# A change to a kernel

A Trainium2 kernel in Tile. Each change is traced through the code before it is run; then its result is given, and at the end why.

## The inputs

From the reference program:

~~~python
D_MODEL = 2048
BATCH = 1
SEQ = 256
DEPTH = 2
DEC_BATCH = 8
DEC_SEQ = 1
PAST_LEN = 2048
PAGE_SIZE = 128
N_MIXERS = 2
EXPAND = 2
D_INNER = EXPAND * D_MODEL
CONV_WIDTH = 3
GROUP_SIZE = 16
N_GROUPS = D_INNER // GROUP_SIZE
STATE_DIM = 64
SCAN_CHUNK = 128
N_CONV_LAYERS = (DEPTH + 1) // N_MIXERS
N_SSM_LAYERS = DEPTH // N_MIXERS
EPS = 1e-6
kernel_name = "hybrid_shortconv_s5_decode_step"
~~~

The reference program's inputs, by name, type and shape:

~~~text
x_prompt: float32 [1, 256, 2048]
x_sample: float32 [8, 1, 2048]
state_conv: float32 [1, 8, 2, 4096]
state_ssm_re: float32 [1, 8, 256, 64]
state_ssm_im: float32 [1, 8, 256, 64]
conv_norm: float32 [1, 2048]
conv_w_in: float32 [1, 2048, 16384]
conv_w: float32 [1, 3, 4096]
conv_w_out: float32 [1, 4096, 2048]
ssm_norm: float32 [1, 2048]
ssm_w_in: float32 [1, 2048, 8192]
ssm_a_re: float32 [1, 256, 64]
ssm_a_im: float32 [1, 256, 64]
ssm_log_dt: float32 [1, 256]
ssm_b_re: float32 [1, 256, 64, 16]
ssm_b_im: float32 [1, 256, 64, 16]
ssm_c_re: float32 [1, 256, 16, 64]
ssm_c_im: float32 [1, 256, 16, 64]
ssm_d: float32 [1, 4096]
ssm_w_glu: float32 [1, 4096, 4096]
ssm_b_glu: float32 [1, 4096]
ssm_w_out: float32 [1, 4096, 2048]
final_norm: float32 [2048]
~~~

## The kernel

This version passes the check below. Parts that the changes do not touch are left out, as marked.

~~~python
import math
from contextlib import ExitStack
import concourse.bass as bass
import concourse.tile as tile
from concourse import mybir
from concourse.masks import make_identity
from concourse._compat import with_exitstack
F32 = mybir.dt.float32
F32R = mybir.dt.float32r
I32 = mybir.dt.int32
AF = mybir.ActivationFunctionType
ALU = mybir.AluOpType
PSUM = bass.MemoryType.PSUM
DRAM = bass.MemoryType.DRAM
D = 2048
DI = 4096
KD = D // 128
KI = DI // 128
NS = 8
LC = 4
NCH = 64
NP = LC * NCH
T = NP + NS
CB = NCH + NS
G = 256
SD = 64
GS = 16
EPS = 1e-6
GB = 64
SWAP = list(range(16, 32)) + list(range(16))
class Lag:
    def __init__(self, us):
        self.us = us
class Stream:
    def __init__(self):
        self.slots, self.now, self.t = [], 0, 0.0
        self.procs, self.sides, self.hooks = [], [], {}
        self.credit = 0.0
        self.fills, self.extra = [], 0.0
        self.between = []
    def spawn(self, gen, wait):
        self.procs.append([self.now + wait, 0.0, gen])
    def side(self, gen):
        self.sides.append([self.now, gen])
    def at(self, slot, fn, *args):
        self.hooks.setdefault(slot, []).append((fn, args))
    def run_procs(self):
        again = True
        while again:
            again = False
            for p in list(self.procs):
                while p in self.procs and p[0] <= self.now and p[1] <= self.t:
                    try:
                        y = next(p[2])
# ... lines 55 to 58 left out
                    except StopIteration:
                        self.procs.remove(p)
                        again = True
    def fill(self, fn):
        self.fills.append(fn)
    def pop_fill(self):
        if self.fills:
            self.fills.pop(0)()
    def run_sides(self, us):
        us += self.extra
        self.credit = min(self.credit + us, us)
        for p in list(self.sides):
            while p in self.sides and p[0] <= self.now and self.credit > 0:
                try:
                    y = next(p[1])
# ... lines 74 to 79 left out
    def go(self, load, conv_h, conv_l, matmuls, ready, first, budget):
        n, u, fresh = len(self.slots), 0, True
        while u < n or self.procs or self.sides:
            if u < n and fresh:
                load(u + 6)
# ... lines 85 to 93 left out
            self.run_sides(budget(u) if go else 3.0)
            while self.fills:
                self.pop_fill()
            self.now += 1
# ... lines 98 to 108 left out
):
    nc = tc.nc
    PE, V, A, P = nc.tensor, nc.vector, nc.scalar, nc.gpsimd
    mult, add, sub = ALU.mult, ALU.add, ALU.subtract
    wq, mq = nc.sync, nc.sync
    const = ctx.enter_context(tc.tile_pool(name="const", bufs=1))
    dram = ctx.enter_context(tc.tile_pool(name="dram", bufs=1, space=DRAM))
    psm = ctx.enter_context(tc.tile_pool(name="psm", bufs=4, space=PSUM))
    pss = ctx.enter_context(tc.tile_pool(name="pss", bufs=2, space=PSUM))
    ident = const.tile([128, 128], F32, name="ident")
    make_identity(nc, ident)
    ones = const.tile([128, 128], F32, name="ones")
    P.memset(ones, 1.0)
    vecs = const.tile([128, 80], F32, name="vecs")
    g_conv, g_ssm, g_fin, bglu = vecs[:, 0:16], vecs[:, 16:32], vecs[:, 32:48], vecs[:, 48:80]
    Rn = const.tile([128, T], F32, name="Rn")
    acc = const.tile([128, T], F32, name="acc")
    lam4 = const.tile([128, 2, G], F32, name="lam4")
    gmask = const.tile([128, 2], F32, name="gmask")
    lam1 = const.tile([128, 2, G], F32, name="lam1")
    x_d = dram.tile([KD, 128, T], F32, name="x_d")
    x1_d = dram.tile([KD, 128, T], F32, name="x1_d")
    z_d = dram.tile([KI, 128, T], F32, name="z_d")
    u_d = dram.tile([KI, 128, T], F32, name="u_d")
    y_d = dram.tile([KI, 128, T], F32, name="y_d")
    vt_d = dram.tile([KI, 128, 4, 128], F32, name="vt_d")
    yt_d = dram.tile([KI, 128, 8, LC, GS], F32, name="yt_d")
    tt_d = dram.tile([KI, 128, 4, 64], F32, name="tt_d")
    bp_d = dram.tile([128, G, GS], F32, name="bp_d")
    cp_d = dram.tile([128, G, GS], F32, name="cp_d")
    h0_d = dram.tile([128, NS, G], F32, name="h0_d")
    wraw = ctx.enter_context(tc.tile_pool(name="wraw", bufs=3))
    wsp = ctx.enter_context(tc.tile_pool(name="wsp", bufs=4))
    s0p = ctx.enter_context(tc.tile_pool(name="s0p", bufs=1))
    s0 = s0p.tile([128, KI, T], F32R, name="s0")
# ... lines 144 to 146 left out
    def load_raw(i, parts=1, between=lambda: None):
        if i < len(run.slots) and run.slots[i]["m"] == 0:
            s = run.slots[i]
            raw = wraw.tile([128, 8, 256], F32, name="raw")
            w, kq, c0 = s["w"], s["kq"], s["c0"]
            src = w[kq * 1024:(kq + 1) * 1024, c0:c0 + 256].rearrange("(k p) n -> p k n", p=128)
            for m in range(parts):
                cols = slice(m * 256 // parts, (m + 1) * 256 // parts)
                wq.dma_start(raw[:, :, cols], src[:, :, cols])
                if m == 0:
                    between()
            raws[i] = raws[i + 1] = raw
    def conv_h(i):
        if i < len(run.slots):
            m = run.slots[i]["m"]
            whs[i] = wsp.tile([128, 8, 128], F32R, name="wh")
            A.activation(whs[i], raws[i][:, :, m * 128:(m + 1) * 128], AF.Copy)
    def conv_l(i):
        if i < len(run.slots):
            m = run.slots[i]["m"]
            wls[i] = wsp.tile([128, 8, 128], F32R, name="wl", bufs=3)
            parts = 2 if n_ssm <= i < n_glu else 1
            for p in range(parts):
                k = slice(p * 8 // parts, (p + 1) * 8 // parts)
                run.fill(lambda k=k: V.tensor_tensor(wls[i][:, k], raws[i][:, k, m * 128:(m + 1) * 128], whs[i][:, k], op=sub))
            if parts == 1:
                run.pop_fill()
    live = [0]
    def evacuate(gen, main):
        yield from gen
        live[0] -= main
    def ready(s):
        return (s["kq"] > 0 or live[0] < 4 or "ps" in s["group"]) and s.get("ready", lambda: True)()
    def matmuls(i):
        s = run.slots[i]
        g = s["group"]
        kq, nkq, m, H, L = s["kq"], s["nkq"], s["m"], s["H"], s["L"]
        if kq == 0:
            live[0] += "ps" not in g
            g["acc"][m] = (psm if "ps" not in g else pss).tile([128, 512], F32, name=g.get("ps", "acc_ps"))
        ps = g["acc"][m][:, :T]
        wh, wl = whs.pop(i), wls.pop(i)
        for k in range(8):
            kt = kq * 8 + k
            first, last = kt == 0, kt == nkq * 8 - 1
            PE.matmul(ps, wh[:, k, :], H(kt), start=first, stop=False)
            PE.matmul(ps, wh[:, k, :], L(kt), start=False, stop=False)
            if i > 1:
                PE.matmul(ps, wl[:, k, :], H(kt), start=False, stop=last)
            if run.between and k % 2 == 0:
                run.between.pop(0)()
        if i <= 1:
            for k in range(8):
                PE.matmul(ps, wl[:, k, :], H(k), start=False, stop=False)
                if run.between and k % 2 == 0:
                    run.between.pop(0)()
            while i == 1 and run.between:
                run.between.pop(0)()
        if kq == nkq - 1:
            spawn(evacuate(g["done"](2 * g["pair"] + m, ps), "ps" not in g), 1)
    def group(w, c0, pair, nkq, H, L, done, kqs=None, g=None, ready=None):
        g = g or dict(acc={}, done=done, pair=pair)
        for kq in (range(nkq) if kqs is None else kqs):
            for m in range(2):
                s = dict(w=w, kq=kq, c0=c0, m=m, nkq=nkq, H=H, L=L, group=g)
                if ready is not None:
                    s["ready"] = lambda kq=kq: ready(kq)
                run.slots.append(s)
        return g
    def split(x_ap, H, L, scale=None):
        if scale is None:
            A.activation(H, x_ap, AF.Copy)
            V.tensor_tensor(L, x_ap, H, op=sub)
        else:
            A.activation(H, x_ap, AF.Copy, scale=scale)
            V.scalar_tensor_tensor(L, x_ap, scale, H, op0=mult, op1=sub)
    def rstd_from(pool, ssum, out, names):
        p, n = out.shape
        v, r, t = (pool.tile([p, n], F32, name=i) for i in names)
        V.tensor_scalar(v, ssum, 1.0 / D, EPS, op0=mult, op1=add)
        A.activation(t, v, AF.Sqrt)
        V.reciprocal(r, t)
        V.tensor_tensor(t, r, r, op=mult)
        V.tensor_tensor(t, t, v, op=mult)
        V.tensor_scalar(t, t, -0.5, 1.5, op0=mult, op1=add)
        V.tensor_tensor(out, r, t, op=mult)
    def rstd_bcast(pool):
        ps = pss.tile([128, 512], F32, name="ps_a")
        PE.matmul(ps[:, :T], ones, acc, start=True, stop=True)
        rstd_from(pool, ps[:, :T], Rn, ("t1", "cv", "zr"))
    def square_into(pool, x_ap, first):
        if first:
            A.activation(acc, x_ap, AF.Square)
        else:
            sq = pool.tile([128, T], F32, name="zr")
            A.activation(sq, x_ap, AF.Square)
            V.tensor_tensor(acc, acc, sq, op=add)
    xgH, xgL = (lambda kt: s0[:, kt, :]), (lambda kt: s0[:, KD + kt, :])
    conv_ctx = ExitStack()
    enter = lambda name, bufs: conv_ctx.enter_context(tc.tile_pool(name=name, bufs=bufs))
    cc = enter("convc", 1)
    cw = cc.tile([128, 96], F32, name="cw")
    R2 = cc.tile([128, T], F32, name="R2")
    ncp = cc.tile([128, 2, KI], F32, name="ncp")
    nus = cc.tile([128, NS, KI], F32, name="nus")
    cs = cc.tile([128, KI, NS], F32, name="cs")
    wk = enter("convwk", 2)
    st_p = tc.tile_pool(name="start", bufs=1)
    sp = st_p.__enter__()
    xin = [sp.tile([128, D], F32, name=f"xin{i}") for i in range(2)]
    xsm = sp.tile([NS, D], F32, name="xsm")
    xT = sp.tile([128, KD, T], F32, name="xT")
    vr = sp.tile([16, 128], F32, name="vr")
    vr2 = sp.tile([64, 128], F32, name="vr2")
    cr = sp.tile([96, 128], F32, name="cr")
    scn = sp.tile([128, 4, 128], F32, name="scn")
    ss0 = sp.tile([128, 3], F32, name="ss0")
    P.memset(ss0, 1.0)
    vec_rows = lambda g: (g.rearrange("o d -> (o d)") if len(g.shape) == 2 else g).rearrange("(k p) -> k p", p=128)
    def load_x(a, b):
        cols = slice(a * 128, b * 128)
        for h in range(2):
            wq.dma_start(xin[h][:, cols], x_prompt[0, h * 128:(h + 1) * 128, cols])
    copies = []
    def x_tile(kt):
        ps = pss.tile([128, 512], F32, name="ps_a" if kt % 2 else "ps_b")
        ks = slice(kt * 128, (kt + 1) * 128)
        for h in range(2):
            out = ps[:, :NP].rearrange("p (s c) -> p c s", s=LC)[:, h * 32:(h + 1) * 32, :]
            PE.transpose(out, xin[h][:, ks], ident)
        PE.transpose(ps[:, 256:T], xsm[:, ks], ident[:NS, :NS])
        A.activation(xgH(kt), ps[:, :T], AF.Copy, scale=g_conv[:, kt:kt + 1])
        if copies:
            A.activation(*copies.pop(), AF.Copy)
        V.scalar_tensor_tensor(xgL(kt), ps[:, :T], g_conv[:, kt:kt + 1], xgH(kt), op0=mult, op1=sub)
        if kt % 2:
            copies.append((xT[:, kt, :], ps[:, :T]))
        else:
            V.tensor_copy(xT[:, kt, :], ps[:, :T])
    epoch = [0]
    def start_rest():
        A.activation(*copies.pop(), AF.Copy)
        wq.dma_start(vr2[0:16], vec_rows(ssm_norm))
        wq.dma_start(vr2[16:32], vec_rows(final_norm))
        wq.dma_start(vr2[32:64], b_glu.rearrange("o (k p) -> (o k) p", p=128))
        wq.dma_start(cr, conv_w.rearrange("o r (k p) -> (o r k) p", p=128))
        for jh in range(8):
            mq.dma_start(scn[jh * 16:jh * 16 + 16].rearrange("p j n -> p (j n)"),
                         state_conv.rearrange("o b r d -> (o b r) d")[:, jh * 512:(jh + 1) * 512])
        for h in range(2):
            junk = sp.tile([128, D], F32, name="junk")
            A.activation(junk, xin[h], AF.Square, accum_out=ss0[:, h:h + 1])
            yield 1
        junk = sp.tile([128, D], F32, name="junk")
        A.activation(junk[:NS], xsm, AF.Square, accum_out=ss0[:NS, 2:3])
        yield 1
        r3 = sp.tile([128, 3], F32, name="r3")
        rstd_from(sp, ss0, r3, ("n0", "n1", "n2"))
        dg = sp.tile([128, 2, 128], F32, name="dg")
        dgs = sp.tile([NS, NS], F32, name="dgs")
        for h in range(2):
            V.tensor_scalar(dg[:, h], ident, r3[:, h:h + 1], None, op0=mult)
        V.tensor_scalar(dgs, ident[:NS, :NS], r3[:NS, 2:3], None, op0=mult)
        yield 1
        ps = pss.tile([128, 512], F32, name="ps_a")
        for h in range(2):
            out = ps[:, :NP].rearrange("p (s c) -> p c s", s=LC)[:, h * 32:(h + 1) * 32, :]
            PE.matmul(out, ones, dg[:, h], start=True, stop=True)
        PE.matmul(ps[:, 256:T], ones[:NS, :], dgs, start=True, stop=True)
        ps2 = pss.tile([128, 512], F32, name="ps_b")
        PE.transpose(ps2[:, :96], cr, ident[:96, :96])
        PE.transpose(ps2[:, 96:160], vr2, ident[:64, :64])
        A.activation(Rn, ps[:, :T], AF.Copy)
        V.tensor_tensor(R2, Rn, Rn, op=mult)
        V.tensor_copy(cw, ps2[:, :96])
        V.tensor_copy(vecs[:, 16:80], ps2[:, 96:160])
        epoch[0] = 1
        yield 1
        mq.dma_start(ncv_sample[0, :, 0, :], state_conv[0, :, 1, :])
        for kt in range(KD):
            mq.dma_start(x_d[kt], xT[:, kt, :])
        ps = pss.tile([128, 512], F32, name="ps_b")
        for jl in range(4):
            PE.transpose(ps[:, jl * 128:(jl + 1) * 128], scn[:, jl, :], ident)
        yield 1
        sv = ps.rearrange("p (jl jh b r) -> p jh jl b r", jl=4, jh=8, r=2)
        by_tile = lambda t: t.rearrange("p (jh jl) -> p jh jl", jl=4)[:, :, :, None].to_broadcast([128, 8, 4, NS])
        cst = sp.tile([128, KI, NS], F32, name="cst")
        split_j = lambda t: t.rearrange("p (jh jl) b -> p jh jl b", jl=4)
        V.tensor_tensor(split_j(cs), sv[:, :, :, :, 0], by_tile(cw[:, 0:32]), op=mult)
        V.tensor_tensor(split_j(cst), sv[:, :, :, :, 1], by_tile(cw[:, 32:64]), op=mult)
        V.tensor_tensor(cs, cs, cst, op=add)
        st_p.__exit__(None, None, None)
        second_stage()
    yHL = [None, None]
    tabs = {}
    def second_stage():
        hla = enter("hla", 1)
        yHL[0] = [hla.tile([128, 16, T], F32R, name=f"ya{i}") for i in range(2)]
        tb = enter("tab", 1)
        tabs["lam"] = tb.tile([128, 2, 4, G], F32, name="lamT")
        tabs["F"] = tb.tile([128, 2, 4, G], F32, name="Ft")
        tabs["dcol"] = tb.tile([128, 128], F32, name="dcol")
        tabs["msk"] = tb.tile([128, LC], F32, name="msk")
        tabs["eye"] = tb.tile([128, LC, GS], F32, name="eye")
        pre_p = tc.tile_pool(name="pre", bufs=1)
        pr = pre_p.__enter__()
        left = [2]
        def finish(gen):
            yield from gen
            left[0] -= 1
            if left[0] == 0:
                pre_p.__exit__(None, None, None)
                hlb = enter("hlb", 1)
                yHL[1] = [hlb.tile([128, 16, T], F32R, name=f"yb{i}") for i in range(2)]
                side(table_chunks(enter("chunk", 1)))
        side(finish(tables(pr)))
        side(finish(state_layout(pr)))
    def tables(pr):
        lamT, Ft, dcol, msk, eye = (tabs[k] for k in ("lam", "F", "dcol", "msk", "eye"))
        nt = lambda name: pr.tile([128, 2, SD], F32, name=name)
        ar, ai = nt("ar"), nt("ai")
        mq.dma_start(ar, a_re[0].rearrange("(a g) p -> g a p", a=2))
        mq.dma_start(ai, a_im[0].rearrange("(a g) p -> g a p", a=2))
        ld = pr.tile([128, 2], F32, name="ld")
        ldr = pr.tile([2, 128], F32, name="ldr")
        mq.dma_start(ldr, log_dt.rearrange("o (a g) -> (o a) g", a=2))
        dr = pr.tile([128, 2, GS], F32, name="dr")
        mq.dma_start(dr, d_skip.rearrange("o (j gl h) -> (o j) gl h", gl=2, h=GS))
        ev = ident.rearrange("p (a s h) -> p a s h", a=2, h=GS)
        P.tensor_copy(eye, ev[:, 0])
        yield 2
        V.tensor_tensor(eye, eye, ev[:, 1], op=add)
        V.tensor_reduce(msk, eye, axis=mybir.AxisListType.X, op=add)
        gm = pr.tile([128, 2, LC], F32, name="gm")
        V.tensor_reduce(gm, ident.rearrange("p (s g h) -> p g s h", s=LC, g=2), axis=mybir.AxisListType.X, op=add)
        V.tensor_reduce(gmask, gm, axis=mybir.AxisListType.X, op=add)
        drr = pr.tile([128, 2, LC, GS], F32, name="drr")
        P.tensor_copy(drr, dr[:, :, None, :].to_broadcast([128, 2, LC, GS]))
        ps = pss.tile([128, 512], F32, name="ps_a")
        PE.transpose(ps[:, :2], ldr, ident[:2, :2])
        yield 1
        V.tensor_copy(ld, ps[:, :2])
        ps = pss.tile([128, 512], F32, name="ps_a")
        PE.transpose(ps[:, :128], drr.rearrange("j a s h -> j (a s h)"), ident)
        yield 1
        V.tensor_copy(dcol, ps[:, :128])
        M = 12582912.0
        def exp_(out, x, shape, tag):
            k, r, q = (pr.tile(shape, F32, name=f"e{tag}{i}") for i in range(3))
            ki = pr.tile(shape, I32, name=f"e{tag}i")
            c1 = C_T if shape[-1] > 2 else C_S
            V.tensor_scalar(k, x, 1.4426950408889634, M, op0=mult, op1=add)
            V.tensor_scalar(k, k, M, None, op0=sub)
            V.tensor_scalar(k, k, -126.0, 127.0, op0=ALU.max, op1=ALU.min)
            yield 3 * c1
            V.scalar_tensor_tensor(r, k, -0.693359375, x, op0=mult, op1=add)
            V.scalar_tensor_tensor(r, k, 2.12194440e-4, r, op0=mult, op1=add)
            V.tensor_scalar(q, r, 1.0 / 5040, None, op0=mult)
            yield 3 * c1
            for c in (1.0 / 720, 1.0 / 120, 1.0 / 24, 1.0 / 6, 0.5, 1.0):
                V.scalar_tensor_tensor(q, q, c, r, op0=add, op1=mult)
                yield c1
            V.tensor_scalar(k, k, 127.0, 8388608.0, op0=add, op1=mult)
            V.tensor_copy(ki, k)
            V.scalar_tensor_tensor(out, q, 1.0, ki.bitcast(F32), op0=add, op1=mult)
            yield 3 * c1
        dt = pr.tile([128, 2], F32, name="dt")
        yield from exp_(dt, ld, [128, 2], "d")
        zr, zi = nt("zr"), nt("zi")
        dtb = dt[:, :, None].to_broadcast([128, 2, SD])
        V.tensor_tensor(zr, ar, dtb, op=mult)
        V.tensor_tensor(zi, ai, dtb, op=mult)
        yield 2.00 * C_T
        er = nt("er")
        yield from exp_(er, zr, [128, 2, SD], "z")
        n, r, r2, sn, co, sg = nt("n"), nt("r"), nt("r2"), nt("sn"), nt("co"), nt("sg")
        V.tensor_scalar(n, zi, 1.0 / math.pi, M, op0=mult, op1=add)
        V.tensor_scalar(n, n, M, None, op0=sub)
        V.scalar_tensor_tensor(r, n, -3.140625, zi, op0=mult, op1=add)
        V.scalar_tensor_tensor(r, n, -9.67502593994140625e-4, r, op0=mult, op1=add)
        V.scalar_tensor_tensor(r, n, -1.509957990978376432e-7, r, op0=mult, op1=add)
        yield 5.00 * C_T
        V.tensor_scalar(sg, n, 0.5, M, op0=mult, op1=add)
        V.tensor_scalar(sg, sg, M, -2.0, op0=sub, op1=mult)
        V.tensor_tensor(sg, sg, n, op=add)
        V.tensor_tensor(sg, sg, sg, op=mult)
        V.tensor_scalar(sg, sg, -2.0, 1.0, op0=mult, op1=add)
        yield 5.00 * C_T
        V.tensor_tensor(er, er, sg, op=mult)
        V.tensor_tensor(r2, r, r, op=mult)
        yield 2.00 * C_T
# ... lines 439 to 456 left out
        def cmul(orr, oi, xr, xi, yr, yi):
            V.tensor_tensor(t1, xr, yr, op=mult)
            V.tensor_tensor(t2, xi, yi, op=mult)
            V.tensor_tensor(orr, t1, t2, op=sub)
            yield 3.00 * C_T
            V.tensor_tensor(t1, xr, yi, op=mult)
            V.tensor_tensor(t2, xi, yr, op=mult)
            V.tensor_tensor(oi, t1, t2, op=add)
            yield 3.00 * C_T
# ... lines 466 to 485 left out
        def spread(re, im, dst):
            w = pr.tile([128, 2, 2, 4, 2, 16], F32, name="spr")
# ... lines 488 to 493 left out
            ps = pss.tile([128, 512], F32, name="ps_a")
# ... lines 495 to 505 left out
    def state_layout(pr):
        for which, (re, im, dst) in enumerate(((b_re, b_im, bp_d), (c_re, c_im, cp_d))):
            for a2 in range(2):
                bo = pr.tile([128, 128, GS], F32, name="bo")
                bn = [pr.tile([128, 1024], F32, name=f"bn{c}") for c in range(2)]
# ... lines 511 to 514 left out
                for hq in range(4):
                    bw = pr.tile([128, 4, 4, 2, 16], F32, name="bw", bufs=2)
# ... lines 517 to 520 left out
                    ps = pss.tile([128, 512], F32, name="ps_b")
# ... lines 522 to 528 left out
        for a2 in range(2):
            ho = pr.tile([128, NS, 128], F32, name="bo")
            hn = [pr.tile([128, NS, SD], F32, name=f"bn{c}") for c in range(2)]
# ... lines 532 to 534 left out
            for bq in range(2):
                hw = pr.tile([128, 4, 4, 2, 16], F32, name="bw", bufs=2)
# ... lines 537 to 540 left out
                ps = pss.tile([128, 512], F32, name="ps_b")
# ... lines 542 to 547 left out
    def table_chunks(ck):
        lamT, Ft, dcol, msk, eye = (tabs[k] for k in ("lam", "F", "dcol", "msk", "eye"))
        full = [128, 8, LC, GS]
        def by_rows(d, t):
            dv = d.rearrange("(s g h) q n -> g s h (q n)", s=LC, g=2)
            for g in range(2):
                mq.dma_start(dv[g], t[g * 64:g * 64 + 64])
        def load(j):
            bp = ck.tile([128, 8, GS], F32, name="bp", bufs=2)
            cp = ck.tile([128, 8, GS], F32, name="cp", bufs=2)
            mq.dma_start(bp, bp_d[:, 8 * j:8 * j + 8, :])
            mq.dma_start(cp, cp_d[:, 8 * j:8 * j + 8, :])
            return bp, cp
        def products(j, X0, Y, vt):
            mq.dma_start(yt_d[j], Y[:, :, 1:5, :])
            by_rows(vt_d[j], vt.rearrange("p q n -> p (q n)"))
            pk = pss.tile([128, 512], F32, name="ps_a")
            pkv = pk[:, :256].rearrange("p (q n) -> p q n", q=4)
            for g in range(8):
                PE.matmul(pkv[(g % 2) * 64:(g % 2) * 64 + 64, g // 2, :],
                          X0[:, g].rearrange("p s h -> p (s h)"),
                          Y[:, g, 0:4, :].rearrange("p s h -> p (s h)"), start=True, stop=True)
            return pkv
        def toeplitz(j, pkv):
            tt = ck.tile([128, 4, 64], F32, name="tt")
            V.tensor_tensor(tt, eye.rearrange("p s h -> p (s h)")[:, None, :].to_broadcast([128, 4, 64]),
                            dcol[:, 4 * j:4 * j + 4, None].to_broadcast([128, 4, 64]), op=mult)
            yield 0.33
            for s in range(LC):
                V.scalar_tensor_tensor(tt[:, :, 16 * s:], pkv[:, :, :64 - 16 * s], msk[:, s:s + 1],
                                       tt[:, :, 16 * s:], op0=mult, op1=add)
                yield 0.35 - 0.07 * s
            by_rows(tt_d[j], tt.rearrange("p q n -> p (q n)"))
        nxt = load(0)
        yield 3
        prev = None
        for j in range(KI):
            bp, cp = nxt
            g8 = slice(8 * j, 8 * j + 8)
            if j + 1 < KI:
                nxt = load(j + 1)
            tab = lambda t, half: t[:, half, :, g8].rearrange("p s g -> p g s")[:, :, :, None].to_broadcast(full)
            row = lambda t: t[:, :, None, :].to_broadcast(full)
            sh = ck.tile([128, 2, 8, GS], F32, name="shf")
            V.stream_shuffle(sh[:, 0], bp, SWAP)
            V.stream_shuffle(sh[:, 1], cp, SWAP)
            yield 0.45
            X = ck.tile(full, F32, name="X")
            V.tensor_tensor(X, tab(Ft, 0), row(bp), op=mult)
            yield 0.6
            m = ck.tile(full, F32, name="mt")
            V.tensor_tensor(m, tab(Ft, 1), row(sh[:, 0]), op=mult)
            yield 0.6
            V.tensor_tensor(X, X, m, op=add)
            yield 0.6
            pkv = products(j - 1, *prev) if j else None
            yield 1
            X0 = ck.tile(full, F32, name="X0")
            A.activation(X0, row(X[:, :, 3, :]), AF.Copy)
            ps = pss.tile([128, 512], F32, name="ps_b")
            for q in range(4):
                PE.transpose(ps[:, q * 128:(q + 1) * 128],
                             X[:, 2 * q:2 * q + 2].rearrange("p g s h -> p (g s h)"), ident)
            Y = ck.tile([128, 8, 5, GS], F32, name="Y", bufs=2)
            A.activation(Y[:, :, 0, :], cp, AF.Copy)
            V.tensor_tensor(Y[:, :, 1:5, :], tab(lamT, 0), row(cp), op=mult)
            yield 0.6
            m = ck.tile(full, F32, name="mt")
            V.tensor_tensor(m, tab(lamT, 1), row(sh[:, 1]), op=mult)
            yield 0.6
            V.tensor_tensor(Y[:, :, 1:5, :], Y[:, :, 1:5, :], m, op=sub)
            yield 0.6
            if j:
                yield from toeplitz(j - 1, pkv)
            vt = ck.tile([128, 4, 128], F32, name="vt")
            A.activation(vt.rearrange("p q n -> p (q n)"), ps, AF.Copy)
            prev = (X0, Y, vt)
        yield 1
        pkv = products(KI - 1, *prev)
        yield 1
        yield from toeplitz(KI - 1, pkv)
    CP0 = 2 * NCH
    UW = CP0 + T
    t1s, ues, cvs = {}, {}, {}
    def conv_c(j, ps):
        while epoch[0] < 1:
            yield 1
        t1s[j] = wk.tile([128, T], F32, name="t1")
        V.tensor_tensor(t1s[j], ps, R2, op=mult)
    def conv_v(j, ps):
        ue = wk.tile([128, UW], F32, name="ue")
        halves = lambda a: ue[:, a:a + 128].rearrange("p (a c) -> p a c", a=2)
        P.memset(halves(0)[:, :, 0:1], 0.0)
        V.tensor_tensor(ue[:, CP0:], ps, t1s.pop(j), op=mult)
        yield 1
        last = halves(CP0 + 128)
        A.activation(halves(0)[:, :, 1:], last[:, :, 0:63], AF.Copy)
        A.activation(ncp[:, :, j:j + 1], last[:, :, 63:64], AF.Copy)
        A.activation(nus[:, :, j], ue[:, CP0 + NP:], AF.Copy)
        cvs[j] = cv = wk.tile([128, T], F32, name="cv")
        V.tensor_scalar(cv, ue[:, CP0:], cw[:, 64 + j:65 + j], None, op0=mult)
        V.tensor_tensor(cv[:, NP:], cv[:, NP:], cs[:, j, :], op=add)
        yield 1
        V.scalar_tensor_tensor(cv[:, :NP], ue[:, 64:64 + NP], cw[:, 32 + j:33 + j], cv[:, :NP], op0=mult, op1=add)
        V.scalar_tensor_tensor(cv[:, :NP], ue[:, 0:NP], cw[:, j:j + 1], cv[:, :NP], op0=mult, op1=add)
        yield 1
        V.tensor_tensor(cv, cv, Rn, op=mult)
    def conv_z(j, ps):
        zr = wk.tile([128, T], F32, name="zr")
        V.tensor_tensor(zr, ps, Rn, op=mult)
        yield 1
        A.activation(zr, zr, AF.Silu)
        yield 1
        V.tensor_tensor(cvs[j], cvs[j], zr, op=mult)
    def conv_b(j, ps):
        cv = cvs.pop(j)
        V.tensor_tensor(cv, ps, cv, op=mult)
        yield 1
        while yHL[j // 16] is None:
            yield 1
        H, L = yHL[j // 16][0][:, j % 16, :], yHL[j // 16][1][:, j % 16, :]
        A.activation(H, cv, AF.Copy)
        yield 1
        V.tensor_tensor(L, cv, H, op=sub)
    def conv_states():
        o = wk.tile([128, UW], F32, name="ue")[:, :384].rearrange("p (i n) -> p i n", i=3)
        ps = pss.tile([128, 512], F32, name="ps_a")
        PE.transpose(ps[:64, :128], ncp.rearrange("p r j -> p (r j)"), ident)
        for i in range(2):
            PE.transpose(ps[:, 128 + i * 128:256 + i * 128],
                         nus[:, i * 4:i * 4 + 4, :].rearrange("p b j -> p (b j)"), ident)
        yield 1
        A.activation(o[:64, 0, :], ps[:64, :128], AF.Copy)
        A.activation(o[:, 1:3, :].rearrange("p i n -> p (i n)"), ps[:, 128:384], AF.Copy)
        yield 1
        mq.dma_start(ncv_prompt[0, 0].rearrange("r (j p) -> (r j) p", p=128), o[:64, 0, :])
        for i in range(2):
            for b in range(4):
                mq.dma_start(ncv_sample[0, i * 4 + b, 1, :].rearrange("(j p) -> j p", p=128),
                             o[b * 32:(b + 1) * 32, 1 + i, :])
    xrs = {}
    def conv_out(n, ps):
        x1 = wk.tile([128, T], F32, name="cv")
        V.tensor_tensor(x1, ps, xrs.pop(n), op=add)
        split(x1, xgH(n), xgL(n), g_ssm[:, n:n + 1])
        yield 1
        mq.dma_start(x1_d[n], x1)
        square_into(wk, x1, n == 0)
        if n == KD - 1:
            yield 1
            rstd_bcast(wk)
            epoch[0] = 2
            while run.sides:
                yield 1
            ssm_stage()
    def load_res(src, pool, name):
        def go(n):
            xrs[n] = pool().tile([128, T], F32, name=name)
            mq.dma_start(xrs[n], src[n])
            return
            yield
        return go
# ... lines 710 to 713 left out
    n_conv_in = len(run.slots)
    cH = lambda kt: yHL[kt // 16][0][:, kt % 16, :]
    cL = lambda kt: yHL[kt // 16][1][:, kt % 16, :]
    res = load_res(x_d, lambda: wk, "t1")
    for jp in range(KD // 2):
# ... lines 719 to 723 left out
    NB = G // GB
    TB = GB // 8
    NSL = 83
# ... lines 727 to 729 left out
    def ssm_stage():
        conv_ctx.close()
        ss["ybp"] = ctx.enter_context(tc.tile_pool(name="ybp", bufs=1))
        ss["yb"] = ss["ybp"].tile([128, KI, T], F32, name="yb32")
        ss["sw"] = sw = ctx.enter_context(tc.tile_pool(name="sw", bufs=2))
        ss["S1"] = sw.tile([128, NSL, GB], F32, name="S1", bufs=1)
        ss["uct"] = sw.tile([128, 8, CB], F32, name="uct", bufs=1)
        ss["sv_p"] = tc.tile_pool(name="sv", bufs=1)
        ss["sv"] = sv = ss["sv_p"].__enter__()
        ss["S0"] = sv.tile([128, NSL, GB], F32, name="S0")
        ss["ucv"] = sv.tile([128, 8, CB], F32, name="ucv")
# ... lines 741 to 750 left out
    def pair_rows(i):
        return u_d[2 * i:2 * i + 2].rearrange("j (jl x) t -> x (j jl) t", x=2 * GS)
    def by_group(dst, src):
        for g in range(2):
            A.activation(dst[:, :, g, :], src, AF.Copy, scale=gmask[:, g:g + 1])
    def u_out(j, ps):
        while "sw" not in ss:
            yield 1
        ut = ss["sw"].tile([128, T], F32, name="ut")
        V.tensor_tensor(ut, ps, Rn, op=mult)
        yield 1
        mq.dma_start(u_d[j], ut)
        u_done[0] = j + 1
    def z_out(j, ps):
        zt = ss["sw"].tile([128, T], F32, name="zt", tag="ut")
        A.activation(zt, ps, AF.Copy)
        yield 1
        zq.dma_start(z_d[j], zt)
    vl, tl = {}, {}
    vm, vd, tm = [0], [0], [0]
    def v_load():
        for i in range(NC2):
            while u_done[0] < 2 * i + 2 or vm[0] < i:
                yield 1
            rows = pair_rows(i)
# ... lines 776 to 778 left out
            at = run.t + U_LAG
            while vd[0] < i:
                yield 1
            vt = ss["sv"].tile([128, 2, 4, 128], F32, name="vt")
            mq.dma_start(vt, vt_d[2 * i:2 * i + 2].rearrange("j p q n -> p j q n"))
            vl[i] = (vt, max(at, run.t + 4.0))
    def v_proc():
        for q in range(NB):
            S = ss[f"S{q % 2}"]
            for i in range(q * TB // 2, (q + 1) * TB // 2):
                while i not in vl or run.t < vl[i][1]:
                    yield 1
                vt, _ = vl.pop(i)
                ub = ss["sv"].tile([128, 8, 2, CB], F32, name="ub")
                by_group(ub, ss["ucv"])
                vm[0] = i + 1
                yield V_MASK
                while q >= 2 and tw_done[0] <= i - TB:
                    yield 1
                for jj in range(2):
                    g0 = (2 * i + jj - q * TB) * 8
                    for h in range(2):
                        ps = pss.tile([128, 512], F32, name="ps_a")
                        for k in range(2):
                            PE.matmul(ps[:, k * 2 * CB:(k + 1) * 2 * CB], vt[:, jj, 2 * h + k, :],
                                      ub[:, jj * 4 + 2 * h + k].rearrange("p a c -> p (a c)"), start=True, stop=True)
                        spawn(v_evac(S, ps, g0 + 4 * h), 1)
                    run.extra += 0.96
                    if jj == 0:
                        yield 1
                vd[0] = i + 1
            while q >= 2 and tw_done[0] < (q - 1) * TB // 2:
                yield 1
            mq.dma_start(S[:, 0:NS, :], h0_d[:, :, q * GB:(q + 1) * GB])
            yield 1
            v_done[0] = q + 1
    def v_evac(S, ps, g):
        A.activation(S[:, NS + 1:NS + 1 + CB, g:g + 4].rearrange("p c g -> p g c"),
                     ps[:, :4 * CB].rearrange("p (g c) -> p g c", c=CB), AF.Copy)
        return
        yield
    def split_pool():
        while tw_done[0] < (NB - 1) * TB // 2:
            yield 1
        ss["sv_p"].__exit__(None, None, None)
        ss["lp"] = ctx.enter_context(tc.tile_pool(name="lp", bufs=1))
        ss["L"] = ss["lp"].tile([128, KI, T], F32R, name="l0")
    def scan_proc():
        sw = ss["sw"]
        for q in range(NB):
            while v_done[0] <= q:
                yield 1
            S = ss[f"S{q % 2}"]
            gs = slice(q * GB, (q + 1) * GB)
            a4 = lam4[:, :, gs]
            for c in range(1, NCH):
                cur, nxt, sh = NS + c, NS + c + 1, 81 + c % 2
                pr = sw.tile([128, 2, GB], F32, name="prod", bufs=1)
# ... lines 837 to 845 left out
            sh8 = sw.tile([128, NS, GB], F32, name="sh8", tag="big", bufs=1)
# ... lines 847 to 858 left out
    def state_out(q, S):
        sw, bank = ss["sw"], "ps_a" if q < NB - 1 else "ps_b"
        gs = slice(q * GB, (q + 1) * GB)
        so = sw.tile([128, 4, 2, SD], F32, name="so", tag="big", bufs=1)
        sp = sw.tile([GB, 2, SD], F32, name="sp", **(dict(tag="ut") if q < NB - 1 else dict(tag="ubt", bufs=1)))
        ps = pss.tile([128, 512], F32, name=bank)
# ... lines 865 to 867 left out
        ps2 = pss.tile([128, 512], F32, name="ps_b")
# ... lines 869 to 880 left out
    def tw_load():
        for i in range(NC2):
            while u_done[0] < 2 * i + 2 or tm[0] < i:
                yield 1
            rows = pair_rows(i)
# ... lines 886 to 889 left out
            yt = ss["sw"].tile([128, 2, 8, LC, GS], F32, name="yt", bufs=T_BUFS)
            mq.dma_start(yt, yt_d[two].rearrange("j p g s h -> p j g s h"))
            tt = ss["sw"].tile([128, 2, 4, 64], F32, name="tt", bufs=T_BUFS)
            mq.dma_start(tt, tt_d[two].rearrange("j p q n -> p j q n"))
            tl[i] = (yt, tt, run.t + U_LAG)
    def tw_proc():
        sw = ss["sw"]
        for q in range(NB):
            S = ss[f"S{q % 2}"]
            for i in range(q * TB // 2, (q + 1) * TB // 2):
                while i not in tl or run.t < tl[i][2]:
                    yield 1
                yt, tt, _ = tl.pop(i)
                ub = sw.tile([128, 8, 2, CB], F32, name="ubt", bufs=1)
# ... lines 904 to 906 left out
                if i == q * TB // 2:
                    while scan_done[0] <= q:
                        yield 1
                    if q < NB - 1:
                        spawn(state_out(q, S), 0)
                yo = sw.tile([128, 8, CB], F32, name="yo")
                g0 = (2 * i - q * TB) * 8
                for p in range(2):
                    ps = pss.tile([128, 512], F32, name="ps_b")
                    for jl in (2 * p, 2 * p + 1):
                        a = (jl % 2) * 2 * CB
                        for jj in range(2):
                            PE.matmul(ps[jj * 64:jj * 64 + 64, a:a + 2 * CB], tt[:, jj, jl, :],
                                      ub[:, jj * 4 + jl].rearrange("p g c -> p (g c)"), start=True, stop=False)
                        for gl in range(2):
                            for jj in range(2):
# ... lines 923 to 949 left out
    for half, done in ((0, u_out), (1, z_out)):
        for jp in range(KI // 2):
            group(ssm_w_in[0], half * DI + jp * 256, jp, 2, xgH, xgL, done)
    bH, bL = (lambda kt: s0[:, kt, :]), (lambda kt: ss["L"][:, kt, :])
    g_split = [0]
    def split4(kts):
        for kt in kts:
            while y_done[0] <= kt or "L" not in ss or g_split[0] < kt:
                yield 1
            split(ss["yb"][:, kt, :], bH(kt), bL(kt))
            g_split[0] = kt + 1
    zts = {}
    g_out = [0]
    def glu_in(j):
        while y_done[0] < (j + 1 if j < 2 else KI) or g_out[0] < j - 1:
            yield 1
        zt = ss["sw"].tile([128, T], F32, name="zt", tag="ut" if j < 2 else "yt")
# ... lines 967 to 970 left out
        sz = ss["sw"].tile([128, T], F32, name="sz", tag="big" if j < 2 else "tt", bufs=1 if j < 2 else None)
# ... lines 972 to 977 left out
    def glu_out(j, ps):
        while j not in zts:
            yield 1
        sg = ss["sw"].tile([128, T], F32, name="sg", tag="yo")
        A.activation(sg, ps, AF.Sigmoid, bias=bglu[:, j:j + 1])
        yield 1
        V.tensor_tensor(ss["yb"][:, j, :], zts.pop(j), sg, op=mult)
        g_out[0] = j + 1
# ... lines 986 to 1007 left out
    def token_sums(a, c):
        for h, n in ((0, 128), (1, 128), (2, NS)):
            PE.matmul(outs["ssq"][:n, c + h:c + h + 1], a[:, h * 128:h * 128 + n], ones[:, 0:1], start=True, stop=True)
    def ssm_out(n, ps):
        sw = ss["sw"]
        if n == 0:
            ybf = ss["yb"].rearrange("p k t -> p (k t)")
            outs["p"] = ybf[:, 0:2 * D].rearrange("p (h d) -> p h d", h=2)
            outs["s"] = ybf[:NS, 2 * D:3 * D]
            outs["one"] = sw.tile([128, 1], F32, name="one", tag="uct", bufs=1)
        if n == KD - 1:
            outs["ssq"] = pss.tile([128, 512], F32, name="ps_b")
            token_sums(acc, 0)
        x2 = sw.tile([128, T], F32, name="yn", tag="tt")
        V.tensor_tensor(x2, ps, xrs.pop(n), op=add)
        xg = sw.tile([128, T], F32, name="xg", tag="ut")
        V.tensor_scalar(xg, x2, g_fin[:, n:n + 1], None, op0=mult)
        if n == 0:
            A.activation(acc, x2, AF.Square)
        else:
            sq = sw.tile([128, T], F32, name="sq", tag="ubt", bufs=1)
            A.activation(sq, x2, AF.Square)
            if n < KD - 1:
                V.tensor_tensor(acc, acc, sq, op=add)
                if n == KD - 2:
                    A.activation(outs["one"], ones[:, 0:1], AF.Sqrt)
            else:
                token_sums(sq, 3)
        if n < KD - 1:
            yield 1
        tp = pss.tile([128, 512], F32, name="ps_a")
        for h in range(2):
            PE.transpose(tp[:, h * 128:(h + 1) * 128], xg[:, h * 128:(h + 1) * 128], ident)
        PE.transpose(tp[:NS, 256:384], xg[:, NP:], ident)
        if n < KD - 1:
            yield 1
        ns = slice(n * 128, (n + 1) * 128)
        A.activation(outs["p"][:, :, ns], tp[:, :256].rearrange("p (h n) -> p h n", h=2), AF.Copy)
        A.activation(outs["s"][:, ns], tp[:NS, 256:384], AF.Copy)
    def split_out(kts):
        for kt in kts:
            split(ss["yb"][:, kt, :], bH(kt), bL(kt))
        return
        yield
    res2 = load_res(x1_d, lambda: ss["sw"], "yt")
    for jp in range(KD // 2):
        a = len(run.slots)
        group(ssm_w_out[0], jp * 256, jp, 4, bH, bL, ssm_out)
        for m in range(2):
            run.at(a + 3 + m, res2, 2 * jp + m)
        if jp == 0:
            for kq in range(4):
                for m in range(2):
                    run.at(a + 2 * kq - 2 + m, split_out, range(kq * 8 + m * 4, kq * 8 + m * 4 + 4))
    n_ssm, n_glu = n_conv_in + 64, n_conv_in + 64 + 128
    U_LAG, Y_ST, Y_LD, T_BUFS = 8.0, 11.0, 10.0, 2
    V_MASK, T_MASK, Y_POOL = 1, 1, 5
    C_T, C_S, zq, lq = 0.3, 0.2, P, mq
    B_CONV, B_OUT, B_U, B_Z = 1.1, 1.3, 1.35, 1.65
    ctx.enter_context(tc.manual_schedule())
    A.dma_start(vr, vec_rows(conv_norm))
    A.activation(ss0[:, 2:3], ss0[:, 2:3], AF.Copy)
    load_x(0, 4)
    wq.dma_start(xsm, x_sample.rearrange("b o d -> (b o) d"))
    load_x(4, 8)
    load_raw(0, 2, lambda: load_x(8, 16))
    load_raw(2)
    load_raw(4)
    ps = pss.tile([128, 512], F32, name="ps_a")
    PE.transpose(ps[:, :16], vr, ident[:16, :16])
    V.tensor_copy(vecs[:, 0:16], ps[:, :16])
    for kt in range(8):
        x_tile(kt)
        if kt == 5:
            conv_h(0)
        if kt == 6:
            conv_l(0)
    conv_h(1)
    tiles = [(lambda kt=kt: x_tile(kt)) for kt in range(8, KD)]
    ch, cl = (lambda i: lambda: conv_h(i)), (lambda i: lambda: conv_l(i))
    run.between = tiles[0:2] + [cl(1)] + tiles[2:4] + [ch(2)] + tiles[4:6] + [cl(2)] + tiles[6:8] + [ch(3), ch(4), cl(3)]
    spawn(start_rest(), 2)
    run.go(load_raw, conv_h, conv_l, matmuls, ready, 2, lambda u: B_CONV if u < n_conv_in else B_OUT if u < n_ssm else B_U if u < n_ssm + 64 else B_Z)
    sw = ss["sw"]
    ps = outs["ssq"]
    rt, ssq = (sw.tile([128, 3], F32, name=n, tag=t, bufs=1) for n, t in (("rt", "big"), ("ssq", "S1")))
    P.memset(ssq, 1.0)
    V.tensor_copy(ssq[:, 0:2], ps[:, 0:2])
    V.tensor_copy(ssq[:NS, 2:3], ps[:NS, 2:3])
    V.tensor_tensor(ssq[:, 0:2], ssq[:, 0:2], ps[:, 3:5], op=add)
    V.tensor_tensor(ssq[:NS, 2:3], ssq[:NS, 2:3], ps[:NS, 5:6], op=add)
    rstd_from(sw, ssq, rt, ("yo", "yt", "ut"))
    yp = y_prompt.rearrange("o (c s) d -> (o s) c d", s=LC)
    o01, osm = outs["p"], outs["s"]
    for h, c0, c1, eng in ((0, 0, 512, V), (0, 1024, 2048, A), (0, 512, 1024, V), (1, 0, 1024, V), (1, 1024, 2048, A)):
        cols = slice(c0, c1)
        if eng is V:
            V.tensor_scalar(o01[:, h, cols], o01[:, h, cols], rt[:, h:h + 1], None, op0=mult)
        else:
            A.activation(o01[:, h, cols], o01[:, h, cols], AF.Copy, scale=rt[:, h:h + 1])
    for h, c0, c1 in ((0, 0, 512), (0, 512, 1024), (0, 1024, 2048), (1, 0, 1024), (1, 1024, 2048)):
        for s in range(2):
            wq.dma_start(yp[2 * h + s, :, c0:c1], o01[s * NCH:(s + 1) * NCH, h, c0:c1])
    V.tensor_scalar(osm, osm, rt[:NS, 2:3], None, op0=mult)
    wq.dma_start(y_sample.rearrange("b o d -> (b o) d"), osm)
_INS = ["x_prompt", "x_sample", "state_conv", "state_ssm_re", "state_ssm_im",
        "conv_norm", "conv_w_in", "conv_w", "conv_w_out",
        "ssm_norm", "ssm_w_in", "ssm_a_re", "ssm_a_im", "ssm_log_dt", "ssm_b_re", "ssm_b_im",
        "ssm_c_re", "ssm_c_im", "ssm_d", "ssm_w_glu", "ssm_b_glu", "ssm_w_out", "final_norm"]
_OUTS = [((1, 256, D), "float32"), ((8, 1, D), "float32"), ((1, 1, 2, DI), "float32"), ((1, 8, 2, DI), "float32"),
         ((1, 1, G, SD), "float32"), ((1, 1, G, SD), "float32"), ((1, 8, G, SD), "float32"), ((1, 8, G, SD), "float32")]
def kernel(**inputs):
    import numpy as _np
    import concourse.bacc as _bacc
    import concourse.tile as _tile
    from concourse import mybir as _mybir
    from concourse.bass_utils import run_bass_kernel_spmd as _run
    nc = _bacc.Bacc("TRN2", target_bir_lowering=False, num_devices=1)
    arrays, args = {}, []
    for name in _INS:
        a = _np.ascontiguousarray(inputs[name])
        arrays[f"in_{name}_dram"] = a
        args.append(nc.dram_tensor(f"in_{name}_dram", a.shape, _mybir.dt.from_np(a.dtype), kind="ExternalInput").ap())
    for i, (shape, dtype) in enumerate(_OUTS):
        dt = _mybir.dt.from_np(_np.dtype(dtype))
        args.append(nc.dram_tensor(f"out_{i}_dram", shape, dt, kind="ExternalOutput").ap())
    with _tile.TileContext(nc) as tc:
        tile_hybrid_conv_s5_step(tc, *args)
    r = _run(nc, [arrays], core_ids=[0])
    return tuple(r.results[0][f"out_{i}_dram"] for i in range(len(_OUTS)))
~~~

## The check

Each version is built for the chip and then run in the instruction-level simulator with its race detector on. The run must end, and the outputs must be finite and agree with the reference within bounds. A version can fail by a data race, a semaphore race, a deadlock, NaN or inf, wrong values, a read of memory that it has not written, or a refusal by the build. The simulator fills memory that was never written with NaN and refuses most reads of bytes that still belong to an earlier tile. Tile gives a tile its slot at its first write; tiles of one tag take their slots in the order in which the code first writes them, while other ready work may be reordered; a deadlock over slots is found when the kernel is built. The race detector takes semaphore waits and drains, with what follows from them, as order. Queue order serves between TensorE's matmuls and transposes, except in the row-tile case below; on another engine it does not order a compute instruction's write after an earlier compute instruction's read, whatever the distance. It also counts as data races, when nothing orders them, two engines on one PSUM bank and 32-partition quadrant, reads included; two matmuls from different row tiles of one tiling mode into one bank and quadrant; and two Pool instructions in which different Q7 cores both read or both write the same 16 partitions, the cores being counted from each operand's start partition. A wait on an engine's compute instruction covers its earlier compute instructions. Most reads of SBUF or PSUM bytes last written under another tensor's name are refused, padding included.

## Change 1, to the kernel above

~~~diff
--- before.py
+++ after.py
@@ -268,6 +268,10 @@
         for h in range(2):
             wq.dma_start(xin[h][:, cols], x_prompt[0, h * 128:(h + 1) * 128, cols])
     copies = []
+    idle = psm.tile([128, 512], F32, name="acc_ps")
+    def busy(n, cols):
+        for _ in range(n):
+            PE.matmul(idle[:, :cols], ones, ones[:, :cols], start=True, stop=True)
     def x_tile(kt):
         ps = pss.tile([128, 512], F32, name="ps_a" if kt % 2 else "ps_b")
         ks = slice(kt * 128, (kt + 1) * 128)
@@ -283,6 +287,8 @@
             copies.append((xT[:, kt, :], ps[:, :T]))
         else:
             V.tensor_copy(xT[:, kt, :], ps[:, :T])
+        if kt < 8:
+            busy(1, 64)
     epoch = [0]
     def start_rest():
         A.activation(*copies.pop(), AF.Copy)
@@ -307,7 +313,7 @@
         for h in range(2):
             V.tensor_scalar(dg[:, h], ident, r3[:, h:h + 1], None, op0=mult)
         V.tensor_scalar(dgs, ident[:NS, :NS], r3[:NS, 2:3], None, op0=mult)
-        yield 1
+        yield 2
         ps = pss.tile([128, 512], F32, name="ps_a")
         for h in range(2):
             out = ps[:, :NP].rearrange("p (s c) -> p c s", s=LC)[:, h * 32:(h + 1) * 32, :]
@@ -375,7 +381,7 @@
         mq.dma_start(dr, d_skip.rearrange("o (j gl h) -> (o j) gl h", gl=2, h=GS))
         ev = ident.rearrange("p (a s h) -> p a s h", a=2, h=GS)
         P.tensor_copy(eye, ev[:, 0])
-        yield 2
+        yield 6
         V.tensor_tensor(eye, eye, ev[:, 1], op=add)
         V.tensor_reduce(msk, eye, axis=mybir.AxisListType.X, op=add)
         gm = pr.tile([128, 2, LC], F32, name="gm")
@@ -1073,6 +1079,7 @@
     load_raw(0, 2, lambda: load_x(8, 16))
     load_raw(2)
     load_raw(4)
+    busy(10, 128)
     ps = pss.tile([128, 512], F32, name="ps_a")
     PE.transpose(ps[:, :16], vr, ident[:16, :16])
     V.tensor_copy(vecs[:, 0:16], ps[:, :16])
~~~

### Trace

1. The hunks in order.
- A new tile `idle` in `psm`, tag `acc_ps` (4 slots, one PSUM bank each), and `busy`, which runs fp32 matmuls of `ones` into it.
- `x_tile(kt)` for kt < 8 ends with `busy(1, 64)`.
- `start_rest`, after the `dg`/`dgs` writes: `yield 1` becomes `yield 2`.
- `tables`, after `P.tensor_copy(eye, ...)`: `yield 2` becomes `yield 6`.
- `busy(10, 128)` before the `vr` transpose.

2. Operands of `busy`. `ones` is [128,128] F32, written by `P.memset(ones, 1.0)` before any call. The output is idle[:, :64] or idle[:, :128], 512 bytes at most in one 2 KiB bank, all 128 partitions. The rows are the full K=128, so no second row tile enters that bank. fp32 SBUF operands into fp32 PSUM are legal. Nothing reads `idle`, and nothing needs to.

3. Does `idle` starve `acc_ps`? `live[0] < 4` counts only group tiles, so four of them can be live beside `idle`. The last access of `idle` is in x_tile(7), emitted before `run.go`. The fourth group tile can take that bank, and its wait is on TensorE matmuls that are already earlier in the queue. That closes the deadlock question. No VectorE or ScalarE instruction touches the bank while `idle` owns it. The PSUM page of the Trainium skill names collisions per bank and quadrant between different engines, and here there is only one engine.

4. `busy(1, 64)` in x_tile follows the reads of `ps` by A and V, but writes another bank. `ones` is only read. Nothing opens here.

5. `tables` `yield 6`. `eye`, `msk`, `gmask` and `dcol` are written later by the same generator. `table_chunks`, which reads `eye`, starts only from `finish` when `left[0] == 0`, hence after `tables` has ended. Part of `tables` is left out, but this gate is printed. The longer yield moves no reader ahead of its writer there.

6. `start_rest` `yield 2`. `spawn(start_rest(), 2)` sets its time to now = 2. Lines 55 to 58 are left out; integer yields are read as slots, as `spawn` with `self.now + wait` and the test `p[0] <= self.now` suggest. Before the change:
- now 2, 3, 4: the three `junk` activations.
- now 5: `r3`, `dg`, `dgs`.
- now 6: `Rn`, `R2`, `cw`, `epoch[0] = 1`.
- now 7: `x_d` stores and the `scn` transposes.
- now 8: `V.tensor_tensor(split_j(cs), ...)`, `cst`, and the add into `cs`.

After the change the last three land at now 7, 8 and 9.

7. Who reads those products, and when? conv_c waits in `while epoch[0] < 1`, so it follows `R2`. `start_rest` stands first in `procs`, so at now 7 epoch is set, then conv_c(0) and conv_c(1) write `t1s`. conv_v has no epoch test. Does `t1s.pop(j)` come too early? The group lines 710 to 713 are left out, but data dependence puts c before v (`t1s`), v before z and b (`cvs`). With two groups of four slots, v's m = 0 closes at slot 6.

8. Are slots 0 to 7 stalled? `ready` tests `live[0] < 4` only at kq == 0. With two c tiles waiting, the v tiles see live 2 and 3. No stall, so slot 6 runs at now 6. `spawn(evacuate(...), 1)` then starts conv_v(0) at now 7. conv_c(0) is ahead of it in the list, so the pop succeeds.

9. After `yield 1`, conv_v(0) runs its second step at now 8. It contains `V.tensor_scalar(cv, ue[:, CP0:], cw[:, 64 + j:65 + j], ...)`; `cw` is written at now 7, which closes. It then contains `V.tensor_tensor(cv[:, NP:], cv[:, NP:], cs[:, j, :], op=add)`, j = 0. Who wrote `cs`? Its first write is the final step of `start_rest`. Before the change that step ran at now 8, ahead of conv_v in the list, with no slack. Now it runs at now 9.

10. Does any gate delay conv_v? `epoch` is set one step before the transposes and two before `cs`, and conv_v does not test it. Tile's dependencies follow the order in which the code issues accesses, so a read issued before the first write gets no edge to it. `cs` is allocated in `convc` with no memset, so its bytes have no writer at that point. conv_v(1), one slot later, reads at now 9, after the write.

11. Weighing. `busy` and the `tables` delay close. The riskiest access is conv_v(0)'s read of `cs[:, 0, :]` at now 8 against a first write at now 9. This holds on every run schedule, given the usual group order in the left-out lines. NaN downstream would only follow from that read. The forecast is a read of memory never written, with some doubt left by the unprinted lines of `go` and of the conv groups.

Verdict before the run: it reads memory that it has not written, or goes out of bounds (chance of passing: 17 in 100).

### Result

The version read memory that it had not written, or went out of bounds.

~~~text
RuntimeError: Attempt to read data for sbuf tensor cs_107 (id: 19) accessed memory that's uninitialized
~~~

## Trying a fix

Steps 9 and 10 found it: `cs_107` is the tile `cs`, read by conv_v(0) at now 8 while `yield 2` moves its first write to now 9. The repair makes conv_v wait for that write, which keeps the longer yield.

~~~diff
--- before.py
+++ after.py
@@ -291,4 +291,5 @@
             busy(1, 64)
     epoch = [0]
+    cs_done = [0]
     def start_rest():
         A.activation(*copies.pop(), AF.Copy)
@@ -343,4 +344,5 @@
         V.tensor_tensor(split_j(cst), sv[:, :, :, :, 1], by_tile(cw[:, 32:64]), op=mult)
         V.tensor_tensor(cs, cs, cst, op=add)
+        cs_done[0] = 1
         st_p.__exit__(None, None, None)
         second_stage()
@@ -653,4 +655,6 @@
         cvs[j] = cv = wk.tile([128, T], F32, name="cv")
         V.tensor_scalar(cv, ue[:, CP0:], cw[:, 64 + j:65 + j], None, op0=mult)
+        while cs_done[0] < 1:
+            yield 1
         V.tensor_tensor(cv[:, NP:], cv[:, NP:], cs[:, j, :], op=add)
         yield 1
~~~

The flag is set only after the last write of `cs`, so every read in conv_v is issued later and gets its dependency. conv_v(0) likely slips one slot and ends at now 11, before the likely multiply of `cvs[0]` at 13. No tile is added. The remaining risks are the left-out group lines and the longer yield in `tables`, which delays `yHL[1]`; its readers wait for it in conv_b. Both weigh little. Chance of passing: 88 in 100.

The patched version passed the check.

The run confirms that a test before the `cs` read is enough in this check; the patched version was not run on a chip. The patch cures the order and keeps the change, at the price of a likely one-slot delay of conv_v(0). The try guessed its slots, which rest on left-out lines. "its readers wait for it in conv_b" is inexact: `conv_b` waits until the tiles of `yHL[1]` exist and then fills them, while `cH` and `cL`, through which the later matmuls read them, have no wait of their own in the printed lines. `t1s.pop(j)` still has no test.

## Why change 1 failed

The deciding rule is one of Tile, and the message fits it: Tile derives dependencies from the order in which instructions are issued, so a read issued before the first write gets no edge to it. In the passing kernel both accesses likely fell in one slot, and only the place of `start_rest` ahead in the list protected the read. A chip (not run) would likely add stale SBUF bytes into the sample columns of that tile, so real outputs would be wrong.

The trace in hindsight. Step 9 decided it, on the slot counts of steps 6 to 8, and step 10 holds that no gate stood in between. Step 4 is false in one detail that does not matter here: for odd `kt` below 8 the ScalarE copy of `ps` waits in `copies` for the next tile, so `busy(1, 64)` is issued before that read, though into another bank.

Step 6 rested on left-out `run_procs` lines for the meaning of a yield, and steps 7 and 8 on unprinted conv groups. The message confirms an unwritten read of `cs`, and the pass of the patched version fits the missing test, but the exact slots and the reading instruction stay unprinted. Since the patched version keeps `busy` and `yield 6`, its pass agrees with steps 3 and 5 that they raise no fault in this check.

To carry over. When a change lengthens a yield in a hand-scheduled generator, list every tile that its later steps write first, and check that each consumer is still issued after that write. A test of a flag set after the write ensures this; an order that rests on slot counts has to be counted again.
